# A change to a kernel

A Trainium2 kernel in raw Bass. Each change is traced through the code before it is run; then its result is given, and at the end why.

## The inputs

From the reference program:

~~~python
D_MODEL = 1024
BATCH = 1
SEQ = 256
DEPTH = 1
DEC_BATCH = 8
DEC_SEQ = 1
PAST_LEN = 2048
PAGE_SIZE = 128
POOL_WIDTH = D_MODEL // 2
POOL_GROUPS = 4
POOL_GROUP_DIM = POOL_WIDTH // POOL_GROUPS
POOL_WINDOWS = (2, 4, 8, 16)
POOL_HIST = max(POOL_WINDOWS) - 1
MLSTM_WIDTH = D_MODEL - POOL_WIDTH
MLSTM_HEADS = 4
HEAD_DIM = MLSTM_WIDTH // MLSTM_HEADS
CHUNK = 128
MIX_WIDTH = POOL_WIDTH + MLSTM_WIDTH
IN_COLS = POOL_WIDTH + 4 * MLSTM_WIDTH + 2 * MLSTM_HEADS
N_EXPERTS = 32
TOP_K = 4
D_FF = D_MODEL
SWIGLU_ALPHA = 1.702
SWIGLU_LIMIT = 7.0
MOE_BLOCK = 128
PLE_DIM = 256
DN_ALPHA = (2 * DEPTH) ** 0.25
DN_BETA = (8 * DEPTH) ** -0.25
LN_EPS = 1e-5
F32 = jnp.float32
kernel_name = 'hybrid_pool_mlstm_moe_deepnorm_step'
_drawn_inputs = setup_inputs
def setup_inputs(seed: int = 0) -> dict:
    key = jax.random.key(seed)
    ks = jax.random.split(key, 27)
    def nrm(k, shape, s):
        return s * jax.random.normal(k, shape, F32)
    H, dh = MLSTM_HEADS, HEAD_DIM
    return {
        'x_prompt': nrm(ks[0], (BATCH, SEQ, D_MODEL), 1.0),
        'x_sample': nrm(ks[1], (DEC_BATCH, DEC_SEQ, D_MODEL), 1.0),
        'state_pool': nrm(ks[2], (DEPTH, DEC_BATCH, POOL_HIST, POOL_WIDTH), 1.0),
        'state_mlstm_C': nrm(ks[3], (DEPTH, DEC_BATCH, H, dh, dh), 0.1),
        'state_mlstm_n': nrm(ks[4], (DEPTH, DEC_BATCH, H, dh), 0.1),
        'state_mlstm_m': nrm(ks[5], (DEPTH, DEC_BATCH, H), 0.5),
        'p_prompt': nrm(ks[6], (DEPTH, BATCH, SEQ, PLE_DIM), 1.0),
        'p_sample': nrm(ks[7], (DEPTH, DEC_BATCH, DEC_SEQ, PLE_DIM), 1.0),
        'w_in': nrm(ks[8], (DEPTH, D_MODEL, IN_COLS), D_MODEL ** -0.5),
        'b_i': nrm(ks[9], (DEPTH, H), 0.1),
        'b_f': jax.random.uniform(ks[10], (DEPTH, H), F32, 3.0, 6.0),
        'w_pool': nrm(ks[11], (DEPTH, POOL_GROUPS, POOL_GROUP_DIM, POOL_GROUP_DIM), POOL_GROUP_DIM ** -0.5),
        'pool_scale': 1.0 + nrm(ks[12], (DEPTH, POOL_WIDTH), 0.1),
        'mh_g': 1.0 + nrm(ks[13], (DEPTH, MLSTM_WIDTH), 0.1),
        'w_out': nrm(ks[14], (DEPTH, MIX_WIDTH, D_MODEL), DN_BETA * MIX_WIDTH ** -0.5),
        'ln1_g': 1.0 + nrm(ks[15], (DEPTH, D_MODEL), 0.1),
        'ln1_b': nrm(ks[16], (DEPTH, D_MODEL), 0.02),
        'w_router': nrm(ks[17], (DEPTH, D_MODEL, N_EXPERTS), D_MODEL ** -0.5),
        'b_router': nrm(ks[18], (DEPTH, N_EXPERTS), 0.01),
        'w_mlp1': nrm(ks[19], (DEPTH, N_EXPERTS, D_MODEL, 2 * D_FF), D_MODEL ** -0.5),
        'b_mlp1': nrm(ks[20], (DEPTH, N_EXPERTS, 2 * D_FF), 0.02),
        'w_mlp2': nrm(ks[21], (DEPTH, N_EXPERTS, D_FF, D_MODEL), DN_BETA * D_FF ** -0.5),
        'b_mlp2': nrm(ks[22], (DEPTH, N_EXPERTS, D_MODEL), 0.02),
        'ln2_g': 1.0 + nrm(ks[23], (DEPTH, D_MODEL), 0.1),
        'ln2_b': nrm(ks[24], (DEPTH, D_MODEL), 0.02),
        'w_ple': nrm(ks[25], (DEPTH, PLE_DIM, D_MODEL), DN_BETA * PLE_DIM ** -0.5),
        'w_ple_gate': nrm(ks[26], (DEPTH, D_MODEL, D_MODEL), D_MODEL ** -0.5),
    }
def setup_inputs(seed=0):
    import zlib
    import numpy as np
    out = dict(_drawn_inputs(seed))
    spreads = {}
    factors = {'b_router': 3.347, 'b_mlp1': 8.0, 'b_mlp2': 6.29, 'ln2_b': 2.974}
    for name, (base, spread) in spreads.items():
        noise = np.random.default_rng([zlib.crc32(name.encode()), seed]).standard_normal(out[name].shape)
        drawn = base * np.exp(spread * noise) if base else spread * noise
        out[name] = __import__('jax').numpy.asarray(drawn.astype(out[name].dtype))
    for name, factor in factors.items():
        out[name] = (out[name] * factor).astype(out[name].dtype)
    return out
~~~

## The kernel

This version passes the check below. Parts that the changes do not touch are left out, as marked.

~~~python
from contextlib import ExitStack
import numpy as np
import concourse.bass as bass
from concourse import mybir
F32 = mybir.dt.float32
BF16 = mybir.dt.bfloat16
I32 = mybir.dt.int32
U32 = mybir.dt.uint32
ALU = mybir.AluOpType
ACT = mybir.ActivationFunctionType
AX = mybir.AxisListType
P = 128
D = 1024
# ... lines 14 to 16 left out
TOK = SEQ + SAMPLES
# ... lines 18 to 24 left out
EXPERTS = 32
# ... lines 26 to 28 left out
BLOCK = 64
PASSES = -(-TOK // BLOCK)
STEP = 4
TABLE = PASSES * EXPERTS + 2 * STEP
# ... lines 33 to 44 left out
T_U, T_Q, T_K, T_V, T_O = range(0, 20, 4)
TILES = 20
ORDER = (0, 2, 1)
C_ID, C_CAUSAL, C_BEFORE, C_ONES, C_SLOT = 0, 128, 256, 384, 512
# ... lines 49 to 51 left out
C_LIM = C_CNT + 4 * 16
C_BLK = C_LIM + 4
C_EPS = C_BLK + PASSES
# ... lines 55 to 58 left out
C_END = C_PLACE + TABLE
def constants():
    t = np.zeros((P, C_END), np.float32)
    p = np.arange(P)
    t[:, C_ID:C_ID + P] = np.eye(P)
# ... lines 64 to 73 left out
    t[:, C_BLK:C_BLK + PASSES] = -BLOCK * np.arange(PASSES)
# ... lines 75 to 81 left out
def build(nc, consts, x_prompt, x_sample, state_pool, state_C, state_n, state_m, p_prompt, p_sample,
# ... lines 83 to 86 left out
    with ExitStack() as ctx:
# ... lines 88 to 90 left out
        def sem(name):
            if name not in sems:
                sems[name] = ctx.enter_context(nc.semaphore(name))
            return sems[name]
        ctx.enter_context(nc.allow_non_contiguous_dma(reason="gate columns and small states"))
        ring = sb("ring", [P, SLOTS, SLOT])
        cst = sb("cst", [P, C_END])
# ... lines 98 to 106 left out
        pool_side = sb("pool_side", [P, 4 * P + 2 * (16 + SEQ)])
# ... lines 108 to 119 left out
        bank = [ctx.enter_context(nc.psum_tensor(f"bank{b}", [P, 512], F32)) for b in range(8)]
        def wide(main, at, lo, hi):
            if hi <= 3:
                return main[:, 0:3 * WIDE].rearrange("p (h d) -> p h d", h=3)[:, lo:hi]
            return bank[3][:, at:at + WIDE].unsqueeze(1)
# ... lines 125 to 129 left out
        ident = cst[:, C_ID:C_ID + P]
        ones = cst[:, C_ONES:C_ONES + P]
        eps = cst[:, C_EPS:C_EPS + 1]
# ... lines 133 to 162 left out
        row_terms = cst[:, C_BEFORE:C_BEFORE + 2 * EXPERTS]
        stack4 = cst[:, C_BEFORE + 2 * EXPERTS:C_BEFORE + 3 * EXPERTS]
# ... lines 165 to 205 left out
        pos_table = part(3 * TABLE).rearrange("p (c n) -> p c n", c=3)
# ... lines 207 to 255 left out
        total = xT[:, :, :].rearrange("p k n -> p (k n)")[:, 0:2 * D].rearrange("p (c d) -> p c d", c=2)
# ... lines 257 to 281 left out
        def final(c, n):
            return total[0:n, c, :] if c < 2 else xtok[0:n, 2, :]
# ... lines 284 to 298 left out
        before = [2 if s < 4 else 1 if s < 10 else 0 for s in range(SLOTS)]
        @block.sync
        def _(sp):
# ... lines 302 to 317 left out
            sp.dma_start(cst[:, C_ID + P:C_END], consts[:, C_ID + P:C_END]).then_inc(sem("cst_in"), 16)
# ... lines 319 to 369 left out
            def load_late(u):
                sp.dma_start(late[u], unit_weights(EXPERTS - 2 * STEP, u)).then_inc(sem("late_in"), 16)
# ... lines 372 to 384 left out
            sp.wait_ge(sem("z_ready"), 4)
            sp.dma_start(ln1_row, ln1_g.partition_broadcast(P).rearrange("p o d -> p (o d)"))\
              .then_inc(sem("gamma_in"), 16)
# ... lines 388 to 400 left out
            for n in range(SLOTS, UNITS * STEP, 2):
                sp.wait_ge(sem("units_used"), n - SLOTS + 2)
                load_next(n)
            def load_body(e, done, closing=0):
                for n in range(0, UNITS * STEP, 2):
                    j, u = divmod(n, UNITS)
                    single = closing == 2 and j == STEP - 1 and u in SINGLES
# ... lines 408 to 426 left out
            bodies = EXPERTS // STEP
            last = (bodies - 1) * STEP
            with sp.Fori(1, bodies - 2) as i:
                load_body(i * STEP, i * (STEP * UNITS))
            sp.wait_ge(sem("passes_ready"), 1)
            npass = sp.value_load(extra[0:1, 0:1], min_val=0, max_val=PASSES - 1) + 1
            with sp.If(npass > 1):
                with sp.Fori(1, npass) as b:
                    load_body(last - STEP, b * (EXPERTS * UNITS) - 2 * STEP * UNITS)
                    load_body(last, b * (EXPERTS * UNITS) - STEP * UNITS)
                    with sp.Fori(0, bodies - 2) as i:
                        load_body(i * STEP, b * (EXPERTS * UNITS) + i * (STEP * UNITS))
            sp.nop()
            used = npass * (EXPERTS * UNITS)
            load_body(last - STEP, used - 2 * STEP * UNITS, 1)
            load_body(last, used - STEP * UNITS, 2)
# ... lines 443 to 469 left out
        def _(pe):
            pe.wait_ge(sem("pool_chain"), 2)
            for _ in range(4):
                pe.matmul(bank[7][:, 0:2 * P], blank[:, 0:P], blank, start=True, stop=True)
            for g in range(6):
# ... lines 475 to 478 left out
                for k in range(4):
                    last = pe.transpose(bank[g][:, k * P:k * P + n],
                                        xtok[0:n, c, (4 * half + k) * P:(4 * half + k + 1) * P], ident[0:n, 0:n])
                last.then_inc(sem("xT_ps"), 1)
            pe.wait_ge(sem("xT_done"), 6)
            def project(t):
                b, j = t // 4, t % 4
                if t >= 2:
                    name, count = tile_done(t - 2)
                    pe.wait_ge(sem(name), count)
# ... lines 489 to 500 left out
            def turn_tokens(dst, first_tile, c):
                for h in range(HEADS):
                    last = pe.transpose(dst[:, h * P:(h + 1) * P], proj[:, first_tile + h, c * P:(c + 1) * P], ident)
                return last
            def pool_mix(g):
                pe.wait_ge(sem("z_ready"), g + 1)
# ... lines 507 to 522 left out
            def turn_heads(c):
# ... lines 524 to 526 left out
                for h in range(HEADS):
                    last = pe.transpose(bank[6][:, h * P:(h + 1) * P], hout[:, c, h, :], ident)
# ... lines 529 to 545 left out
            pe.matmul(bank[5][0:HEADS, 0:SEQ], ident[0:2 * HEADS, HEADS:2 * HEADS], gates[:, 0:SEQ],
                      start=True, stop=True)
            pe.matmul(bank[5][0:STATES, SEQ:SEQ + 2], s_spread, cst[0:2 * HEADS, C_KIND:C_KIND + 2],
                      start=True, stop=True).then_inc(sem("gates_ps"), 1)
            pe.wait_ge(sem("hist_in"), 16)
            for g in range(4):
                last = pe.matmul(bank[7][:, g * SAMPLES:(g + 1) * SAMPLES], hist[0:SAMPLES * HIST, g * P:(g + 1) * P],
                                 cst[0:SAMPLES * HIST, C_HIST + g * SAMPLES:C_HIST + (g + 1) * SAMPLES],
# ... lines 554 to 559 left out
            for q in range(7):
                pe.transpose(bank[7][:, 4 * q:4 * q + 4], rows[:, q, :], ident[0:HEADS, 0:HEADS])
# ... lines 562 to 565 left out
            def sample_rows(i):
# ... lines 567 to 571 left out
                pe.transpose(bank[6][0:STATES, i * HD:(i + 1) * HD], scol[:, i, :], ident).then_inc(sem("srow_ps"), 1)
# ... lines 573 to 614 left out
            pe.transpose(bank[6][:, STATES:2 * STATES], srow[:, SV, :], ident[0:STATES, 0:STATES])\
# ... lines 616 to 625 left out
            pe.wait_ge(sem("wsum_ready"), 2)
            pe.matmul(bank[7][:, 0:2 * EXPERTS], ones, row_terms, start=True, stop=False)
            pe.matmul(bank[7][:, EXPERTS:2 * EXPERTS], ones[0:1, :], brout[:, :], start=False, stop=True)\
              .then_inc(sem("wsum_ps"), 1)
            project(19)
            pe.wait_ge(sem("terms_done"), 1)
# ... lines 632 to 637 stand in the diff
                    pe.wait_ge(sem("x1T_done"), 4)
                for k in range(2):
                    kk = 4 + 2 * quarter + k
                    last = pe.transpose(QUARTERS[quarter][:, k * P:k * P + P], xtok[:, 1, kk * P:(kk + 1) * P], ident)
                last.then_inc(sem("x1T_ps"), 1)
            def mix(c, banks, ks, halves=(0, 1)):
# ... lines 644 to 651 left out
            def turn_rows(c, half, ready):
# ... lines 653 to 655 left out
                for k in range(4 if c < 2 else KD):
                    kk = 4 * half + k
                    width = n if c == 2 else P
                    last = pe.transpose(b[:, at + k * width:at + k * width + n],
                                        xtok[0:n, c, kk * P:(kk + 1) * P], ident[0:n, 0:n])
# ... lines 661 to 678 left out
            first, second = (bank[0], bank[1]), (bank[2], bank[5])
            mix(0, first, range(4))
# ... lines 681 to 684 left out
            pe.transpose(bank[7][0:STATES, 0:P], scq, ident).then_inc(sem("scq_ps"), 1)
# ... lines 686 to 688 left out
            mix(0, first, range(4, KD))
            turn_heads(1)
            pe.wait_ge(sem("ct_ready"), 2)
            for h in range(HEADS):
                pe.transpose(bank[4][:, h * P:(h + 1) * P], CT[:, h, 0:HD], ident)
            pe.transpose(bank[3][0:HEADS, 0:P], CT[:, :, HD], ident).then_inc(sem("cfin_ps"), 1)
            pe.wait_ge(sem("sample_heads"), 2)
# ... lines 696 to 701 stand in the diff
                w = ring[:, k // 2, :].rearrange("p (k n) -> p k n", k=2)
                for q in range(4):
                    last = pe.matmul(bank[3][32 * q:32 * q + SAMPLES, 0:256], mixT[:, k, SEQ:TOK],
                                     w[:, k % 2, 256 * q:256 * q + 256], start=(k == 0), stop=(k == KD - 1))
            last.then_inc(sem("mix_ps"), 1)
# ... lines 707 to 710 left out
            router(0, 2)
            turn_rows(2, 0, 3)
            logit_rows(0)
            router(2, 3)
            mix(1, second, range(4, 6), (1,))
# ... lines 716 to 723 stand in the diff
                if a == 1:
                    pe.matmul(bank[3][:, EXPERTS:2 * EXPERTS], before16[0:m, :], mask[0:m, 1, :], start=False, stop=False)
                for c in later:
                    pe.matmul(bank[3][:, c * EXPERTS:(c + 1) * EXPERTS], ones16[0:m, :], mask[0:m, a, :],
                              start=False, stop=False)
# ... lines 729 to 739 left out
            pe.matmul(EARLY_PLACES[:, 0:EXPERTS], before16, mask[:, 0, :], start=False, stop=False)
            pe.matmul(EARLY_PLACES[:, EXPERTS:2 * EXPERTS], ones16, mask[:, 0, :], start=False, stop=False)
            pe.matmul(EARLY_PLACES[:, EXPERTS:2 * EXPERTS], before16[0:SAMPLES, :], mask[0:SAMPLES, 2, :],
                      start=False, stop=True).then_inc(sem("pos_ps"), 1)
            pe.matmul(bank[3][:, 0:3 * EXPERTS], ones16[0:1, :], far_row, start=True, stop=False)
# ... lines 745 to 750 stand in the diff
            pe.wait_ge(sem("mask_ready"), 3)
            count_places(1, ()).then_inc(sem("pos_ps"), 1)
            gather_chunk(2)
            def gather(n):
                for c, (_, m) in enumerate(CHUNKS):
                    for h in range(2):
                        if c < 2:
                            where, rows_ = onehot[0:m, c, 0:BLOCK], xtok[0:m, c, 512 * h:512 * h + 512]
                        else:
                            where, rows_ = onehot16, sample_parts[:, 512 * h:512 * h + 512]
                        last = pe.matmul(bank[2][BLOCK * h:BLOCK * (h + 1), :], where, rows_, start=(c == 0), stop=(c == 2))
                last.then_inc(sem("gathered"), 1)
            def turn_places():
                pe.wait_ge(sem("passes_ready"), 1)
                for c, (t0, n) in enumerate(CHUNKS):
                    last = pe.transpose(bank[3][0:2 * EXPERTS, t0:t0 + n],
                                        places[0:n, c].rearrange("p r e -> p (r e)"), ident[0:n, 0:n])
# ... lines 768 to 784 left out
            def turn_gathered():
                for q in range(4):
                    last = pe.transpose(bank[6][:, q * P:(q + 1) * P], xg_of_pairs[:, q // 2, q % 2, :], ident)
                last.then_inc(sem("xgT_ps"), 1)
            def landed(u, i4, closing):
                s = slot_of(u)
                if closing == 2 and u // UNITS == STEP - 1 and (u % UNITS) // 2 * 2 in SINGLES:
# ... lines 792 to 796 left out
            def later_embedding(i, n):
                pe.wait_ge(sem("hotT_done"), n + 2)
                if i == 0:
                    pe.wait_ge(sem("p_in"), 32)
                    for i_, m in ((0, P), (1, SAMPLES)):
                        for k in range(2):
                            last = pe.transpose(LATER[:, 256 * k + P * i_:256 * k + P * i_ + m],
                                                later_p[0:m, i_, k * P:(k + 1) * P], ident[0:m, 0:m])
# ... lines 805 to 819 left out
            def expert(n, j, closing=0):
                i4 = n - j
                final_one = closing == 2 and j == STEP - 1
# ... lines 823 to 834 left out
                for k in range(KD):
# ... lines 836 to 857 left out
                    if k == 1:
                        pe.wait_ge(sem("out_done"), n + 1)
# ... lines 860 to 866 left out
                if not final_one:
# ... lines 868 to 872 left out
                    emptied = LATER_AT.get((closing, j - 1) if j else (closing - 1, STEP - 1))
# ... lines 874 to 878 left out
                if final_one:
                    for _ in range(2):
                        pe.matmul(bank[2][:, 0:384], ident, xtok[:, 0, 0:384], start=True, stop=True)
                for m in range(4):
                    if m == 0:
                        pe.wait_ge(sem("act_ready"), n * 2 + 2)
                    last = pe.transpose(bank[3][:, m * P:(m + 1) * P], act_out[:, m * P:(m + 1) * P], ident)
                last.then_inc(sem("aT_ps"), 1)
                if not final_one:
# ... lines 888 to 919 left out
            npass = pe.value_load(extra[0:1, 0:1], min_val=0, max_val=PASSES - 1) + 1
            with pe.Fori(0, npass * EXPERTS - 2 * STEP, STEP) as n:
                for j in range(STEP):
                    expert(n + j, j)
            for closing in (1, 2):
                for j in range(STEP):
                    expert(npass * EXPERTS + (closing - 3) * STEP + j, j, closing)
            pe.wait_ge(sem("p_in"), 48)
            pe.wait_ge(sem("h_read"), npass * (2 * EXPERTS) + 1)
            pe.wait_ge(sem("xgT_done"), npass * (EXPERTS * KD))
            for k in range(2):
                last = pe.transpose(P_BANK[:, k * P:(k + 1) * P], ring[:, 5, k * P:(k + 1) * P], ident)
            last.then_inc(sem("pT_ps"), 1)
            pe.wait_ge(sem("out_done"), npass * EXPERTS + 1)
            done = npass * (3 * EXPERTS)
            pe.wait_ge(sem("comb_read"), done + 1)
            pe.wait_ge(sem("hotT_done"), npass * EXPERTS)
            combine(0, (STEP - 1) % 2, LAST_BANKS[0])
            combine(2, (STEP - 1) % 2, LAST_BANKS[2])
            pe.wait_ge(sem("xg_copied"), npass * EXPERTS)
            combine(1, (STEP - 1) % 2, LAST_BANKS[1])
# ... lines 941 to 949 left out
            def turn_x2(c, before):
                n = CHUNKS[c][1]
                for half in range(2):
# ... lines 953 to 955 left out
                    for k in range(4):
                        kk = 4 * half + k
                        last = pe.transpose((bank[7], bank[4])[half][:, k * P:k * P + n],
                                            final(c, n)[:, kk * P:(kk + 1) * P], ident[0:n, 0:n])
# ... lines 960 to 991 left out
        def _(dve):
            counts = {}
            def step(ins, name="dve_chain"):
# ... lines 995 to 997 left out
            TT = dve.tensor_tensor
            TS = dve.tensor_scalar
            STT = dve.scalar_tensor_tensor
            def over(col, shape):
                return col.to_broadcast(shape)
# ... lines 1003 to 1015 left out
            def more(ins, name="dve_chain"):
                counts[name] = counts.get(name, 0) + 1
                ins.then_inc(sem(name), 1)
            empty_tile(0)
            dve.wait_ge(sem("cst_in"), 16)
            step(dve.tensor_copy(before16, cst[:, C_BEFORE:C_BEFORE + P]))
            more(dve.tensor_copy(ones16, ones))
            step(dve.tensor_reduce(stack4, ident.rearrange("p (q e) -> p e q", q=4), AX.X, ALU.add), "spread_ready")
            more(dve.memset(far_row, FAR))
            more(dve.memset(mask, 0.0))
            dve.wait_ge(sem("gates_done"), 2)
            step(TT(s_spread.rearrange("g (b h) -> g b h", h=HEADS),
                    gates[:, SEQ:TOK].unsqueeze(2).to_broadcast([2 * HEADS, SAMPLES, HEADS]),
                    cst[0:2 * HEADS, C_HEAD:C_HEAD + STATES].rearrange("g (b h) -> g b h", h=HEADS), ALU.mult),
# ... lines 1030 to 1038 left out
            for c in range(2):
                s = slice(c * P, (c + 1) * P)
                step(dve.tensor_tensor_scan(cumf[:, s], ones[0:HEADS, :], logf[:, s], 0.0, ALU.mult, ALU.add))
                step(TT(rows[:, ROW_G + c, :], gates[0:HEADS, s], cumf[:, s], ALU.subtract))
# ... lines 1043 to 1045 left out
                step(TT(m2 if c else m1, cumf[:, e:e + 1], runmax[:, e:e + 1], ALU.add))
                step(TS(nlast[:, c:c + 1], runmax[:, e:e + 1], -1.0, None, ALU.mult))
                step(TT(rows[:, ROW_EMT + c, :], cumf[:, s], runmax[:, s], ALU.add))
                step(TT(maxdiag[c], runmax[:, s].unsqueeze(1).to_broadcast([HEADS, HEADS, P]),
                        ident[0:HEADS, 0:HEADS].unsqueeze(2).to_broadcast([HEADS, HEADS, P]), ALU.mult),
# ... lines 1051 to 1054 left out
            step(TS(ddiag, ident[0:HEADS, 0:HEADS], rows[:, ROW_SC, P - 1:P], None, ALU.mult), "rows_ready")
# ... lines 1056 to 1061 left out
            for c in range(2):
                dve.wait_ge(sem("scores_ps"), c + 1)
                for h in range(HEADS):
                    g0 = 4 * (ROW_G + c) + h
                    more(TS(decayed[:, c, h, :], bank[2 + c][:, h * P:(h + 1) * P], gcol[:, g0:g0 + 1], 0.0,
                            ALU.subtract, ALU.max), "lag_ready")
            def sample_columns(i):
                more(dve.tensor_copy(scol[:, i, :].rearrange("p (b h) -> p b h", h=HEADS),
# ... lines 1070 to 1073 left out
            step(TT(bsrc[0:2 * EXPERTS, :], bsrc[0:2 * EXPERTS, :], bias_parts[0:2 * EXPERTS, :], ALU.subtract),
# ... lines 1075 to 1083 left out
            step(TT(s_col[S_INTER], s_col[S_M0], s_col[S_LF], ALU.add))
            step(TT(s_col[S_M], s_col[S_INTER], i_, ALU.max))
            step(TS(s_col[S_NM], s_col[S_M], -1.0, None, ALU.mult), "s_m_ready")
            dve.wait_ge(sem("bias_cast"), 2)
            step(TT(bsrc[0:EXPERTS, :], bsrc[0:EXPERTS, :], bias_parts[0:EXPERTS, :], ALU.subtract), "bias_rest")
# ... lines 1089 to 1092 left out
            for c in range(2):
                dve.wait_ge(sem("decay_act"), c + 1)
                more(TT(decayed[:, c], decayed[:, c], cst[:, C_CAUSAL:C_CAUSAL + P].unsqueeze(1)
                        .to_broadcast([P, HEADS, P]), ALU.mult))
# ... lines 1097 to 1101 left out
            step(dve.tensor_tensor_reduce(srow[:, SPROD, :], srow[:, SQ, :], srow[:, SK, :], 1.0, 0.0, ALU.mult, ALU.add,
                                          s_col[S_QK]))
            step(dve.tensor_tensor_reduce(srow[:, SPROD, :], srow[:, SQ, :], srow[:, SN, :], 1.0, 0.0, ALU.mult, ALU.add,
                                          s_col[S_NQ]))
            dve.wait_ge(sem("s_exp_done"), 3)
            step(TT(s_col[S_T], s_col[S_QK], s_col[S_DW], ALU.mult))
            step(STT(s_col[S_DEN], s_col[S_NQ], s_col[S_SC], s_col[S_T], ALU.mult, ALU.add))
            step(TS(srow[:, SPROD, :], srow[:, SK, :], s_col[S_DW], None, ALU.mult))
            step(STT(srow[:, SN, :], srow[:, SN, :], s_col[S_SC], srow[:, SPROD, :], ALU.mult, ALU.add), "srow_ready")
            step(TS(sdiag, ident[0:STATES, 0:STATES], s_col[S_SC], None, ALU.mult), "sdiag_ready")
            for c in range(2):
                dve.wait_ge(sem("scores_ps"), c + 3)
                more(TT(decayed[:, c], decayed[:, c], bank[4 + c][:, :].rearrange("p (h t) -> p h t", h=HEADS),
# ... lines 1115 to 1122 left out
            step(dve.tensor_reduce(scq, qb, AX.X, ALU.add), "scq_ready")
            dve.wait_ge(sem("wr_ready"), 1)
            more(dve.tensor_reduce(row_terms[:, 0:EXPERTS], wrout[:, :, :].rearrange("p k e -> p e k"), AX.X, ALU.add),
                 "wsum_ready")
            more(dve.tensor_reduce(row_terms[:, EXPERTS:2 * EXPERTS], wbeta.rearrange("p k e -> p e k"), AX.X, ALU.add),
                 "wsum_ready")
            dve.wait_ge(sem("tok_ps"), 3)
            more(dve.memset(vtok[:, :, :, HD:WIDE], 1.0))
            step(dve.tensor_copy(vtok[:, 0, :, 0:HD], bank[2][:, :].rearrange("p (h d) -> p h d", h=HEADS)))
            dve.engine_nop().then_inc(sem("vtok_done"), 1)
            step(TT(vweighted, vtok[:, 0], gcol[:, 4 * ROW_WK:4 * ROW_WK + 4].unsqueeze(2)
                    .to_broadcast([P, HEADS, WIDE]), ALU.mult), "vw_ready")
# ... lines 1135 to 1137 left out
            for lo, hi in HEAD_SETS:
                more(dve.tensor_copy(CT[:, lo:hi, :], wide(bank[4], M0, lo, hi)))
                more(dve.tensor_copy(hout[:, 0, lo:hi], wide(bank[2], V0, lo, hi)[:, :, 0:HD]))
                more(dve.tensor_copy(den[:, lo:hi], wide(bank[2], V0, lo, hi)[:, :, HD]))
            dve.wait_ge(sem("dve_chain"), counts["dve_chain"])
            dve.engine_nop().then_inc(sem("num_done"), 1)
            more(dve.engine_nop(), "ct_ready")
            dve.wait_ge(sem("vtok_done"), 2)
            step(TT(vweighted, vtok[:, 1], gcol[:, 4 * ROW_WK + 4:4 * ROW_WK + 8].unsqueeze(2)
                    .to_broadcast([P, HEADS, WIDE]), ALU.mult), "vw_ready")
            def head(c, num, dsum):
                e0 = 4 * (ROW_EMT + c)
                step(STT(den2, dsum, -1.0, dsum, ALU.mult, ALU.max))
                step(TT(den2, den2, gcol[:, e0:e0 + 4], ALU.max))
                step(dve.reciprocal(den2, den2))
                step(TT(hout[:, c], num, den2.unsqueeze(2).to_broadcast([P, HEADS, P]), ALU.mult))
                for h in range(HEADS):
                    more(dve.bn_stats(h_bn[:, h, :], hout[:, c, h, :]))
                dve.wait_ge(sem("dve_chain"), counts["dve_chain"])
                for h in range(HEADS):
                    more(dve.bn_aggr(h_mv[:, h, :], h_bn[:, h, :]), "h_mv_ready")
                dve.wait_ge(sem("h_mv_ready"), counts["h_mv_ready"])
                step(TT(hout[:, c], hout[:, c], h_mv[:, :, 0:1].to_broadcast([P, HEADS, P]), ALU.subtract))
                dve.wait_ge(sem("h_rstd"), c + 1)
                step(dve.reciprocal(h_rstd, h_rstd))
                step(TT(hout[:, c], hout[:, c], h_rstd.unsqueeze(2).to_broadcast([P, HEADS, P]), ALU.mult),
# ... lines 1164 to 1177 left out
            for lo, hi in HEAD_SETS:
                inter = wide(bank[2], I1, lo, hi)
                more(TT(hout[:, 1, lo:hi], inter[:, :, 0:HD],
                        sc1[:, lo:hi].unsqueeze(2).to_broadcast([P, hi - lo, P]), ALU.mult))
                more(TT(den[:, lo:hi], inter[:, :, HD], sc1[:, lo:hi], ALU.mult))
            dve.wait_ge(sem("dve_chain"), counts["dve_chain"])
            for lo, hi in HEAD_SETS:
                inner = wide(bank[5], V1, lo, hi)
                more(TT(hout[:, 1, lo:hi], hout[:, 1, lo:hi], inner[:, :, 0:HD], ALU.add))
                more(TT(den[:, lo:hi], den[:, lo:hi], inner[:, :, HD], ALU.add))
            dve.wait_ge(sem("dve_chain"), counts["dve_chain"])
            dve.engine_nop().then_inc(sem("num_done"), 1)
            head(1, hout[:, 1], den)
            mix_heads(0)
            step(TT(CT, CT, dec_b.unsqueeze(2).to_broadcast([P, HEADS, WIDE]), ALU.mult))
            for lo, hi in HEAD_SETS:
                more(TT(CT[:, lo:hi, :], CT[:, lo:hi, :], wide(bank[4], M1, lo, hi), ALU.add))
            dve.wait_ge(sem("dve_chain"), counts["dve_chain"])
            step(dve.engine_nop(), "ct_ready")
            dve.wait_ge(sem("scq_ps"), 1)
            step(TS(srow[:, SCQ, :], bank[7][0:STATES, 0:P], s_col[S_SC], None, ALU.mult))
            step(STT(srow[:, SY, :], srow[:, SV, :], s_col[S_QK], srow[:, SCQ, :], ALU.mult, ALU.add))
            step(STT(s_col[S_T], s_col[S_DEN], -1.0, s_col[S_DEN], ALU.mult, ALU.max))
            step(TT(s_col[S_T], s_col[S_T], s_col[S_EMT], ALU.max))
# ... lines 1202 to 1215 left out
            def half_stats(c, half, x):
                n = CHUNKS[c][1]
                if c != 1:
                    more(dve.bn_stats(row_bn[c][0:n, 6 * half:6 * half + 6], x))
                else:
                    for i in range(x.shape[-1] // 256):
                        piece = 2 * half + i
                        more(dve.bn_stats(row_bn[1][:, 6 * piece:6 * piece + 6], x[:, 256 * i:256 * i + 256]))
            def moments(c, name):
                n = CHUNKS[c][1]
                width = 24 if c == 1 else 12
                dve.wait_ge(sem("dve_chain"), counts["dve_chain"])
                more(dve.bn_aggr(row_mv[c][0:n, :], row_bn[c][0:n, 0:width]), name)
            def ln1_scale(i, c):
# ... lines 1230 to 1234 left out
                more(STT(row_term[0:n, c, :], row_terms[0:n, 0:EXPERTS], ln1_shift[c][0:n, :],
                         row_terms[0:n, EXPERTS:2 * EXPERTS], ALU.mult, ALU.add))
            def residual(c, half, b):
                x = xtok[:, c, 512 * half:512 * half + 512]
                step(STT(x, x, ALPHA, b[:, :], ALU.mult, ALU.add), "rows_summed")
                half_stats(c, half, x)
            def residual_quarter(quarter):
                x = xtok[:, 1, 512 + 256 * quarter:768 + 256 * quarter]
                step(STT(x, x, ALPHA, bank[5][:, 256 * quarter:256 * quarter + 256], ALU.mult, ALU.add), "rows_summed")
            def route(i):
                c = ORDER[i]
                n = CHUNKS[c][1]
                dve.wait_ge(sem("dve_chain"), counts["dve_chain"])
                dve.wait_ge(sem("logits_ps"), i + 1)
                step(STT(logits[0:n, c, :], logits_bank[c][0:n, P:P + EXPERTS], row_rstd[c][0:n, :], row_term[0:n, c, :],
                         ALU.mult, ALU.add))
# ... lines 1251 to 1253 left out
                step(TT(oh4[0:n], cst[0:n, C_EXP:C_EXP + EXPERTS].unsqueeze(1).to_broadcast([n, TOPK, EXPERTS]),
                        idx4[0:n, :].unsqueeze(2).to_broadcast([n, TOPK, EXPERTS]), ALU.is_equal))
                with nc.allow_low_precision(reason="a sum of zeros and at most one one"):
                    step(dve.tensor_reduce(mask[0:n, c, :], oh4[0:n].rearrange("p k e -> p e k"), AX.X, ALU.add),
                         "mask_ready")
            def peak_of(i):
                c = ORDER[i]
                n = CHUNKS[c][1]
                more(TS(peak[0:n, c:c + 1], top[0:n, c, 0:1], -1.0, None, ALU.mult), "top_ready")
            def gates_of(i):
                c = ORDER[i]
                n = CHUNKS[c][1]
                dve.wait_ge(sem("top_exp"), i + 1)
                step(dve.tensor_tensor_reduce(weight[0:n, c, :], weight[0:n, c, :], mask[0:n, c, :], 1.0, 0.0, ALU.mult,
                                              ALU.add, gate_sum[0:n, c, 0:1]))
                step(dve.reciprocal(gate_sum[0:n, c, 1:2], gate_sum[0:n, c, 0:1]), "gate4_ready")
# ... lines 1270 to 1275 left out
            step(dve.memset(pos_table, FAR))
# ... lines 1277 to 1279 left out
            step(STT(x, x, ALPHA, mix2, ALU.mult, ALU.add), "rows_summed")
# ... lines 1281 to 1291 left out
            for quarter in range(2):
                more(dve.bn_stats(row_bn[1][:, 12 + 6 * quarter:18 + 6 * quarter],
                                  xtok[:, 1, 512 + 256 * quarter:768 + 256 * quarter]))
            moments(1, "row_mv")
            first = pos_table[:, :, 0:EXPERTS]
            def place_rows(c):
                counted = bank[3][:, EXPERTS:2 * EXPERTS] if c == 1 else EARLY_PLACES[:, EXPERTS * c // 2:EXPERTS * c // 2 + EXPERTS]
                more(STT(first[:, c], mask[:, c], -FAR, counted, ALU.mult, ALU.add))
            def first_hot(c):
                return TT(onehot[:, c], cst[:, C_SLOT:C_SLOT + BLOCK], pos_table[:, c, 0:1].to_broadcast([P, BLOCK]),
# ... lines 1302 to 1306 left out
            dve.wait_ge(sem("dve_chain"), counts["dve_chain"])
            more(first_hot(0))
            more(first_hot(2), "onehot_ready")
# ... lines 1310 to 1312 left out
            dve.wait_ge(sem("dve_chain"), counts["dve_chain"])
            first_hot(1).then_inc(sem("onehot_ready"), 1)
            def one_hot(n, parity):
                if n is not None:
                    TT(onehot[:, 0:2], cst[:, C_SLOT:C_SLOT + BLOCK].unsqueeze(1).to_broadcast([P, 2, BLOCK]),
                       pos_table[:, 0:2, bass.ds(n, 1)].to_broadcast([P, 2, BLOCK]), ALU.is_equal)\
                      .then_inc(sem("onehot_ready"), 1)
                    TT(onehot16, cst[0:3 * 32, C_SLOT:C_SLOT + BLOCK],
                       pos_table[0:3 * 32, 2, bass.ds(n, 1)].to_broadcast([3 * 32, BLOCK]), ALU.is_equal)\
# ... lines 1322 to 1324 left out
                dve.tensor_copy(sel[:, parity, :], cst[0:3 * EXPERTS, bass.ds(n + C_SEL, 1)]
                                .to_broadcast([3 * EXPERTS, P])).then_inc(sem("onehot_ready"), 1)
            def hot_turned(n, parity):
                dve.wait_ge(sem("hotT_ps"), n + 1)
                TS(hotT[:, parity, :], bank[5][:, 0:TOK], cst[:, bass.ds(n + C_PLACE, 1)], None, ALU.is_equal)\
                  .then_inc(sem("hotT_done"), 1)
            def turned(n):
                dve.wait_ge(sem("xgT_ps"), n + 1)
                for k in range(KD):
                    q, h = k % 4, k // 4
                    TS(xgT[:, q, h, :], bank[6][:, :].rearrange("p (q h s) -> p q h s", q=4, h=2)[:, q, h, :],
                       ln1_rows_of_pairs[:, 0, 4 * h + q:4 * h + q + 1], ln1_rows_of_pairs[:, 1, 4 * h + q:4 * h + q + 1],
                       ALU.mult, ALU.add).then_inc(sem("xgT_done"), 1)
            def accumulate(c, n, ins_bank):
                if c < 2:
                    for h in range(2):
                        s = slice(512 * h, 512 * h + 512)
                        ins = STT(total[:, c, s], ins_bank[h][:, :], gate_table[:, c, bass.ds(n, 1)], total[:, c, s],
                                  ALU.mult, ALU.add)
                else:
                    for h in range(2):
                        s = slice(P * h, P * h + P)
# ... lines 1347 to 1354 stand in the diff
                dve.wait_ge(sem("out_done"), n + 1)
                if j == 0:
                    dve.wait_ge(sem("sample_moved"), 7)
                if not final_one:
                    one_hot(n + 1, (j + 1) % 2)
                dve.wait_ge(sem("comb_ps"), n * 3 + 3)
                accumulate(2, n, (bank[7], bank[4]))
                for q in range(2):
                    if q == 0:
                        dve.wait_ge(sem("first_half"), n + 1)
                    else:
                        dve.wait_ge(sem("units_used"), n * UNITS + 8)
                    hb = bank[q][:, :].rearrange("p (f two) -> p two f", two=2)
                    dve.wait_ge(sem("act_ready"), n * 2 + q)
                    TS(glu, hb[:, 0, :], LIMIT, None, ALU.min).then_inc(sem("halves_ready"), 1)
                    TS(lin, hb[:, 1, :], LIMIT, -LIMIT, ALU.min, ALU.max).then_inc(sem("halves_ready"), 1)
                    dve.wait_ge(sem("halves_ready"), n * 4 + 2 * q + 2)
                    STT(lin, lin, 1.0, glu, ALU.add, ALU.mult).then_inc(sem("h_read"), 1)
                    dve.wait_ge(sem("h_read"), n * 2 + q + 2)
                    dve.wait_ge(sem("sig_ready"), n * 2 + q + 1)
                    TT(act_out.rearrange("p (a q x) -> p q x a", a=4, q=2)[:, q], lin.rearrange("p (x a) -> p x a", a=4),
                       sig.rearrange("p (x a) -> p x a", a=4), ALU.mult).then_inc(sem("act_ready"), 1)
                if not final_one:
                    hot_turned(n + 1, (j + 1) % 2)
                    turned(n + 1)
                dve.wait_ge(sem("comb_read"), n * 3 + 4)
            dve.wait_ge(sem("dve_chain"), counts["dve_chain"])
            dve.engine_nop().then_inc(sem("h_read"), 1)
            dve.engine_nop().then_inc(sem("comb_read"), 1)
            more(dve.tensor_copy(places, first.unsqueeze(2).to_broadcast([P, 3, 2, EXPERTS])))
            step(dve.tensor_reduce(gsum[:, 0:1], bank[3][:, 3 * EXPERTS:4 * EXPERTS], AX.X, ALU.max))
            step(TS(idx4, cst[:, C_LIM:C_LIM + 4], gsum[:, 0:1], None, ALU.is_lt))
            step(dve.tensor_reduce(gsum[:, 1:2], idx4, AX.X, ALU.add))
            dve.wait_ge(sem("dve_chain"), counts["dve_chain"])
            step(dve.tensor_copy(extra[:, :], gsum[:, 1:2]), "passes_ready")
            one_hot(None, 0)
            def begin_sum(dst, c, name):
                n = CHUNKS[c][1]
                step(STT(dst, xtok[0:n, c, :], ALPHA, ln1_row[0:n, :], ALU.mult, ALU.mult), name)
            more(dve.memset(sample_sum, 0.0))
            dve.wait_ge(sem("pos_ps"), 3)
            step(dve.tensor_copy(place_parts, bank[3][0:2 * EXPERTS, 0:TOK]))
            lower = slice(EXPERTS, 2 * EXPERTS)
# ... lines 1398 to 1424 stand in the diff
                expert(npass * EXPERTS - STEP + j, j, j == STEP - 1)
            done = npass * (3 * EXPERTS)
            def last_sum(c):
                for half in range(2):
                    s = slice(512 * half, 512 * half + 512)
                    step(STT(total[:, c, s], LAST_BANKS[c][half][:, :], gate_table[:, c, bass.ds(npass * EXPERTS, 1)],
                             total[:, c, s], ALU.mult, ALU.add))
                    half_stats(c, half, total[:, c, s])
                dve.engine_nop().then_inc(sem("comb_read"), 1)
            def normalise(i, c):
# ... lines 1435 to 1437 left out
                for s in (slice(0, 512), slice(512, 1024)):
                    x = final(c, n)[:, s]
                    z = x if c < 2 else sample_row[:, s]
                    more(TS(x, z, row_mv[c][0:n, 0:1], row_rstd[c][0:n, :], ALU.subtract, ALU.mult), "ln2_ready")
            def affine(i, c):
# ... lines 1443 to 1448 left out
                step(TT(x, x, ring[0:n, 15, 0:D], ALU.mult))
                step(TT(x, x, ring[0:n, 15, D:2 * D], ALU.add))
            def output(c, s, sig, embedded, rows=None):
# ... lines 1452 to 1455 left out
                step(TT(gate, gate, (ring[0:n, c, :] if rows is None else rows)[:, s], ALU.mult))
                step(TT(final(c, n)[:, s], final(c, n)[:, s], gate, ALU.add), "y_done")
# ... lines 1458 to 1462 left out
            accumulate(2, npass * EXPERTS, LAST_BANKS[2])
# ... lines 1464 to 1481 left out
        def _(act):
            act.dma_start(ident, consts[:, C_ID:C_ID + P]).then_inc(sem("x_in0"), 16)
# ... lines 1484 to 1590 left out
            def turned_rows(c, half, count):
# ... lines 1592 to 1594 left out
                act.wait_ge(sem("x1T_ps"), count)
# ... lines 1596 to 1607 left out
            def top_exp(i):
                c = ORDER[i]
                n = CHUNKS[c][1]
                act.wait_ge(sem("top_ready"), i + 1)
                act.activation(weight[0:n, c, :], logits[0:n, c, :], ACT.Exp, bias=peak[0:n, c:c + 1])\
                   .then_inc(sem("top_exp"), 1)
# ... lines 1614 to 1627 left out
                act.dma_start(eout[BLOCK * half:BLOCK * half + 1, :], ln1_b[0:1, 512 * half:512 * half + 512])\
                   .then_inc(sem("ln1_in"), 16)
            ln1_rows(1, 2, 3)
            turned_rows(1, 0, 4)
            turned_quarter(0)
            turned_quarter(1)
# ... lines 1634 to 1639 stand in the diff
                if i == 0:
                    act.wait_ge(sem("pT_ps"), 1)
                    act.copy(later_pT, LATER[:, :].rearrange("p (k n) -> p k n", k=2)[:, :, 0:P + SAMPLES])\
                       .then_inc(sem("pT_done"), 1)
                elif i < 3:
                    act.wait_ge(sem("ple_ps"), i)
# ... lines 1646 to 1649 left out
            def expert(n, j, closing=0):
                final_one = closing == 2 and j == STEP - 1
                for q in range(2):
                    act.wait_ge(sem("halves_ready"), n * 4 + 2 * q + 1)
                    act.activation(sig, glu, ACT.Sigmoid, scale=SIG).then_inc(sem("sig_ready"), 1)
                if not final_one:
                    act.wait_ge(sem("gathered"), n + 2)
                    act.copy(hist_mix[:, 0:512], bank[2][:, :]).then_inc(sem("xg_copied"), 1)
                act.wait_ge(sem("aT_ps"), n + 1)
                act.copy(aT, bank[3][:, :].rearrange("p (m s) -> p m s", m=4)).then_inc(sem("aT_done"), 1)
                act.wait_ge(sem("units_used"), n * UNITS + UNITS)
                act.copy(eout, bank[4][:, :]).then_inc(sem("out_done"), 1)
                if (closing, j) in LATER_AT:
                    later_embedded(LATER_AT[closing, j])
# ... lines 1664 to 1681 stand in the diff
            for q in range(1, 4):
                act.copy(gate_table[32 * q:32 * q + SAMPLES, 2, :], gate_table[0:SAMPLES, 2, :])\
                   .then_inc(sem("sample_moved"), 1)
            act.wait_ge(sem("sample_moved"), 7)
            act.wait_ge(sem("passes_ready"), 1)
            npass = act.value_load(extra[0:1, 0:1], min_val=0, max_val=PASSES - 1) + 1
            with act.Fori(0, npass * EXPERTS - 2 * STEP, STEP) as n:
                for j in range(STEP):
                    expert(n + j, j)
            for closing in (1, 2):
                for j in range(STEP):
                    expert(npass * EXPERTS + (closing - 3) * STEP + j, j, closing)
# ... lines 1694 to 1713 left out
            def opened(c, i, count):
                act.wait_ge(sem("gate_ps"), count)
# ... lines 1716 to 1722 left out
            act.wait_ge(sem("comb_read"), npass * (3 * EXPERTS) + 3)
# ... lines 1724 to 1742 left out
        def _(pool):
# ... lines 1744 to 1752 left out
            for g, w in enumerate(WINDOWS):
                u = proj[:, T_U + g, :]
                name, count = tile_done(T_U + g)
                pool.wait_ge(sem(name), count)
                step(pool.tensor_copy(window[:, 0, 16:], u[:, 0:SEQ]))
                src, shift = 0, 1
                while shift < w:
                    step(pool.tensor_tensor(window[:, 1 - src, 16:], window[:, src, 16:],
                                            window[:, src, 16 - shift:16 + SEQ - shift], ALU.add))
                    src, shift = 1 - src, 2 * shift
                first = window[:, src, 16:32]
                step(pool.tensor_tensor(first, first, cst[:, C_CNT + 16 * g:C_CNT + 16 * g + 16], ALU.mult))
# ... lines 1765 to 1767 left out
                step(pool.tensor_tensor(hs, hs, u[:, SEQ:TOK], ALU.add))
# ... lines 1769 to 1774 left out
                pool.engine_nop().then_inc(sem("z_ready"), 1)
# ... lines 1776 to 1783 left out
            pool.engine_nop().then_inc(sem("scq_parts"), 1)
            pool.wait_ge(sem("wrout_in"), 96)
            pool.wait_ge(sem("hist_done"), 1)
            step(pool.tensor_tensor(wbeta, wrout[:, :, :],
                                    ln1_cols[:, 1, :].unsqueeze(2).to_broadcast([P, KD, EXPERTS]), ALU.mult))
            step(pool.tensor_tensor(wrout[:, :, :], wrout[:, :, :],
                                    ln1_cols[:, 0, :].unsqueeze(2).to_broadcast([P, KD, EXPERTS]), ALU.mult))
            pool.engine_nop().then_inc(sem("wr_ready"), 1)
            pool.wait_ge(sem("sbc_done"), 1)
            by_states(Cst, Cst, scol[:, 0, :].unsqueeze(2).to_broadcast([P, STATES, HD]), ALU.mult)
            pool.wait_ge(sem("sbc_done"), 2)
            pool.wait_ge(sem("kb_in"), 16)
            by_states(kb, kb, scol[:, 1, :].unsqueeze(2).to_broadcast([P, STATES, HD]), ALU.mult)
            by_states(Cst, Cst, kb, ALU.add)
            pool.engine_nop().then_inc(sem("Cnew_done"), 1)
# ... lines 1799 to 1810 left out
            pool.engine_nop().then_inc(sem("gates_table"), 1)
# ... lines 1812 to 1815 left out
            pool.engine_nop().then_inc(sem("sum_cleared"), 1)
            rows_ = xtok[0:SAMPLES, 2, :]
            pool.wait_ge(sem("sample_begun"), 4)
# ... lines 1819 to 1824 left out
            for i, c in enumerate(ORDER):
                n = CHUNKS[c][1]
                table = gate_table[0:n, c, 1:1 + PASSES * EXPERTS].rearrange("p (b e) -> p b e", b=PASSES)
                pool.wait_ge(sem("gate4_ready"), i + 1)
                step(pool.tensor_scalar(table, weight[0:n, c, :].unsqueeze(1).to_broadcast([n, PASSES, EXPERTS]),
                                        gate_sum[0:n, c, 1:2], None, ALU.mult))
            pool.engine_nop().then_inc(sem("gates_table"), 1)
            pool.wait_ge(sem("total_ready"), 2)
# ... lines 1833 to 1852 left out
~~~

## The check

Each version is built for the chip and then run in the instruction-level simulator with its race detector on. The run must end, and the outputs must be finite and agree with the reference within bounds. A version can fail by a data race, a semaphore race, a deadlock, NaN or inf, wrong values, a read of memory that it has not written, or a refusal by the build. The simulator fills memory that was never written with NaN and refuses most reads of bytes that still belong to an earlier tile.

## Change 1, to the kernel above

~~~diff
--- before.py
+++ after.py
@@ -632,6 +632,9 @@
             for g in range(4):
                 last = pe.transpose(bank[7][0:HIST + SAMPLES, g * P:(g + 1) * P], ukeep[:, g, :], ident)
             last.then_inc(sem("cfin_ps"), 1)
+            def idle_products(where, count):
+                for _ in range(count):
+                    pe.matmul(where[:, 0:2 * P], ident, cst[:, C_ID:C_ID + 2 * P], start=True, stop=True)
             def turn_quarter(quarter):
                 pe.wait_ge(sem("rows_summed"), 5 + quarter)
                 if quarter:
@@ -696,6 +699,7 @@
             pe.transpose(bank[7][:, P:P + STATES], srow[:, SY, :], ident[0:STATES, 0:STATES])\
               .then_inc(sem("scq_ps"), 1)
             pe.wait_ge(sem("hT_done"), 2)
+            idle_products(bank[6], 2)
             pe.wait_ge(sem("shT_done"), 1)
             pe.wait_ge(sem("cfin_done"), 3)
             for k in range(KD):
@@ -716,8 +720,10 @@
             turn_rows(1, 0, 4)
             logit_rows(1)
             mix(1, second, range(6, KD), (1,))
+            idle_products(bank[2], 1)
             turn_quarter(0)
             turn_quarter(1)
+            idle_products(bank[2], 1)
             router(1, 6)
             def count_places(a, later):
                 m = CHUNKS[a][1]
@@ -745,6 +751,7 @@
             count_places(0, (1,))
             count_places(2, (1,))
             logit_rows(2)
+            idle_products(bank[5], 2)
             pe.wait_ge(sem("ln1_ready"), 4)
             pe.wait_ge(sem("onehot_ready"), 1)
             gather_chunk(0)
@@ -1347,8 +1354,12 @@
                         ins = STT(sample_sum[:, s], ins_bank[h][:, 0:P], gate_table[:, 2, bass.ds(n, 1)], sample_sum[:, s],
                                   ALU.mult, ALU.add)
                 ins.then_inc(sem("comb_read"), 1)
-            def expert(n, j, final_one=False):
+            def expert(n, j, final_one=False, first=False):
                 for c in range(2):
+                    if first and c == 1:
+                        for i in range(3):
+                            gates_of(i)
+                        begin_sum(total[:, 1, :], 1, "total_ready")
                     dve.wait_ge(sem("comb_ps"), n * 3 + 1 + c)
                     accumulate(c, n, (bank[7], bank[4]))
                 dve.wait_ge(sem("gathered"), n + 1)
@@ -1398,27 +1409,27 @@
             step(TT(place_parts[lower, :], bank[3][lower, 0:TOK], place_parts[lower, :], ALU.subtract), "places_split")
             dve.wait_ge(sem("small_out"), 16 * SMALL_OUTS)
             turned(0)
-            for c in range(3):
-                more(TT(pos_table[:, c, EXPERTS:PASSES * EXPERTS].rearrange("p (b e) -> p b e", b=PASSES - 1),
-                        first[:, c, :].unsqueeze(1).to_broadcast([P, PASSES - 1, EXPERTS]),
-                        cst[:, C_BLK + 1:C_BLK + PASSES].unsqueeze(2).to_broadcast([P, PASSES - 1, EXPERTS]), ALU.add))
+            hot_turned(0, 0)
             dve.wait_ge(sem("gamma_in"), 16)
+            begin_sum(total[:, 0, :], 0, "total_ready")
+            for i in range(3):
+                peak_of(i)
             dve.wait_ge(sem("dve_chain"), counts["dve_chain"])
             for q in range(4):
                 groups = [a.rearrange("b (h q j) -> b q h j", h=2, q=4)[:, q] for a in (xtok[0:SAMPLES, 2, :], ln1_row[0:SAMPLES, :])]
                 more(STT(sample_sum[32 * q:32 * q + SAMPLES, :].rearrange("b (h j) -> b h j", h=2), groups[0], ALPHA,
                          groups[1], ALU.mult, ALU.mult), "sample_begun")
-            for i in range(3):
-                peak_of(i)
-            hot_turned(0, 0)
-            begin_sum(total[:, 0, :], 0, "total_ready")
-            for i in range(3):
-                gates_of(i)
-            begin_sum(total[:, 1, :], 1, "total_ready")
+            for c in range(3):
+                more(TT(pos_table[:, c, EXPERTS:PASSES * EXPERTS].rearrange("p (b e) -> p b e", b=PASSES - 1),
+                        first[:, c, :].unsqueeze(1).to_broadcast([P, PASSES - 1, EXPERTS]),
+                        cst[:, C_BLK + 1:C_BLK + PASSES].unsqueeze(2).to_broadcast([P, PASSES - 1, EXPERTS]), ALU.add),
+                     "pos_spread" if c == 2 else "dve_chain")
+            dve.wait_ge(sem("gates_table"), 1)
+            for j in range(STEP):
+                expert(j, j, first=(j == 0))
             dve.wait_ge(sem("passes_ready"), 1)
             npass = dve.value_load(extra[0:1, 0:1], min_val=0, max_val=PASSES - 1) + 1
-            dve.wait_ge(sem("gates_table"), 1)
-            with dve.Fori(0, npass * EXPERTS - STEP, STEP) as n:
+            with dve.Fori(STEP, npass * EXPERTS - STEP, STEP) as n:
                 for j in range(STEP):
                     expert(n + j, j)
             for j in range(STEP):
@@ -1634,6 +1645,7 @@
             ln1_root(2, 1)
             parts_out(2)
             ln1_rows(2, 1, 6)
+            act.nop().then_inc(sem("out_done"), 1)
             act.wait_ge(sem("ln1_ready"), 4)
             act.copy(part_high, xtok[0:SAMPLES, 2, :]).then_inc(sem("part_cast"), 1)
             def later_embedded(i):
@@ -1664,18 +1676,17 @@
             act.wait_ge(sem("gathered"), 1)
             act.copy(hist_mix[:, 0:512], bank[2][:, :]).then_inc(sem("xg_copied"), 1)
             warm = stat[:, 57:58]
-            act.wait_ge(sem("sample_begun"), 4)
+            for i in range(3):
+                top_exp(i)
+            act.wait_ge(sem("pos_spread"), 1)
             for q in range(1, 3):
                 act.copy(pos_table[32 * q:32 * q + SAMPLES, 2, :], pos_table[0:SAMPLES, 2, :])\
                    .then_inc(sem("sample_moved"), 1)
-            for i in range(3):
-                top_exp(i)
             act.wait_ge(sem("part_rest"), 1)
             act.copy(part_mid, xtok[0:SAMPLES, 2, :]).then_inc(sem("part_cast"), 1)
             act.wait_ge(sem("part_cast"), 2)
             act.copy(sample_parts[32:32 + SAMPLES, :], part_mid).then_inc(sem("sample_moved"), 1)
             act.activation(warm, eps, ACT.Sigmoid)
-            act.nop().then_inc(sem("out_done"), 1)
             act.wait_ge(sem("part_rest"), 2)
             act.copy(sample_parts[0:SAMPLES, :], part_high).then_inc(sem("sample_moved"), 1)
             act.wait_ge(sem("gates_table"), 2)
~~~

### Trace

1. The diff, hunk by hunk.
- PE: new `idle_products(where, count)`, a closed matmul (`start=True, stop=True`) into `where[:, 0:256]`, reading `ident` and `cst[:, 0:256]`.
- PE: two into bank 6 after `hT_done` 2. One into bank 2 before `turn_quarter(0)` and one after `turn_quarter(1)`. Two into bank 5 after `logit_rows(2)`.
- DVE `expert` gets `first`. Before `c == 1` it runs three `gates_of` and `begin_sum(total[:, 1, :], ...)`.
- DVE prologue: `hot_turned(0, 0)`, `begin_sum` of chunk 0 and the peaks go first, then `sample_begun`, then the `pos_table` spread, whose last write raises the new `pos_spread`. Experts 0 to 3 are peeled before `value_load`; the loop starts at STEP.
- ACT: the `out_done` nop moves up. `top_exp` comes before the `pos_table` copies, which now wait for `pos_spread` instead of `sample_begun` 4.

2. Bank 6. Is it still being read? `turn_heads` writes it and `pe.wait_ge(sem("hT_done"), 2)` stands directly before the idle products. The printed later writer is `turn_gathered`, on the same engine, with MATMULs in program order. The earlier sample transposes into bank 6 have readers in omitted lines, so their release cannot be followed here. `shT_done` is waited after the idle products, but its source is `bank[7][:, P:P+STATES]`, another bank.

3. Bank 2. Its last printed use here is half 0 of chunk 1, read by `residual`, which raises `rows_summed`. `turn_rows(1, 0, 4)` stands before the idle product with argument 4, and its wait line is omitted. The accumulation open just before is `mix(1, second, ..., (1,))`, half 1, hence `second[1]` = bank 5. The Trainium skill's PSUM page says `first_mm` clears the bits of its own bank only, so bank 5 keeps its sum. `QUARTERS` is omitted; were it bank 2, the second idle product would overwrite it. No printed line puts it there. The next content is the gather with `start=(c == 0)`.

4. Bank 5. `residual_quarter` reads it with `rows_summed` reaching 6, and `turn_quarter(1)` waits for 5 + 1 = 6 before these products. Counts in progress stand in `bank[3]`. The banks of `EARLY_PLACES` and `logits_bank` are omitted, so a clash there can be neither shown nor excluded. `hot_turned` reads bank 5 only after `hotT_ps`, raised by later PE work.

5. Operands of the idle products. All fp32, K = 128, M = 128, N = 256, inside one bank: legal. Columns 128 to 255 are C_CAUSAL, loaded by SP under `cst_in`; the printed reuse of constants starts at C_BEFORE = 256. PE itself reads constants such as `C_KIND` and `C_HIST` much earlier in its stream. Transitively, `scores_ps` 3, `decayed` and the heads all follow DVE's `cst_in` wait. The bytes are finite and written.

6. DVE trip counts. For npass = 1: peeled 0..3, loop from 4 below 28, then 28..31, which is 32 experts. For npass = 2: 4 below 60, then 60..63. PE and ACT still run 0 below npass*32 - 8 plus two closing groups, the same total. With plain integers, waits at n = 0 include `comb_ps` 1, 2, 3, `gathered` 1, `out_done` 1; `bass.ds` with an integer was already used by `hot_turned(0, 0)`.

7. Can expert 0 deadlock? It waits `comb_ps` 1 before the gates. PE needs `passes_ready` (raised earlier by DVE), `xgT_done` from `turned(0)` and `out_done` 1; all precede. Then `gates_of(0)` waits `top_exp` 1; ACT needs `gathered` 1 and `top_ready` 1..3, all raised before the experts. ACT then waits `pos_spread` 1, also before. Pool gets `sample_begun` 4 before expert 0 and `gate4_ready` 3 from the three `gates_of`. ACT's seven moves (2 + 1 + 1 + 3) follow `gates_table` 2. DVE asks for `sample_moved` 7 only after the gates. No cycle among the printed waits.

8. Does `hot_turned(0, 0)` moved up wait on something DVE gives later? It needs `hotT_ps` 1. `places_split` and `passes_ready` come before it; the PE lines for the first turning are partly omitted. Nothing printed ties them to `top_ready`, `sample_begun` or the spread.

9. Is `gate_table` read too early? Accumulates 0 and 1 of n = 0 read column 0; the gates go to `1:1 + PASSES * EXPERTS`, and `gates_table` 1 is still waited before the peel. The accumulates first read column 1 at n = 1, after `sample_moved` 7 in expert 0. ACT reaches 7 only past its `gates_table` 2. Closed, with the chunk 2 copies included.

10. Sums. `total[:, 0]` is made by `begin_sum` after `gamma_in`, whose wait is still ahead of it. `total[:, 1]` is made between accumulates 0 and 1, each begun through `step`; `step`'s body is omitted, but its use elsewhere is to wait for its own increment. `sample_sum` is written under `sample_begun`; `accumulate(2, 0)` follows `sample_moved` 7, reached through Pool's wait for `sample_begun` 4 and `part_rest`. The cleared `sample_sum` is covered by the `dve_chain` wait before the four STTs.

11. `pos_table`. The c = 2 spread raises `pos_spread` on completion; ACT waits 1 and copies rows 0:8 to 32 and 64. Columns 0:32 were completed before earlier chain waits. DVE reads the moved rows in `one_hot(1, 1)` after `sample_moved` 7. Spreads c = 0, 1 count in `dve_chain`; the first `step` of `gates_of` uses that chain, so they are complete before column 32 is ever read. `one_hot(1..4)` reads columns below 32. `pos_spread` has one increment and one wait value: no semaphore ambiguity.

12. The nop. A nop does not prove that ACT's earlier work is complete. What did `out_done` 1 protect? The old one followed `part_cast` 2. PE separately waits `ln1_ready` 4 before `gather_chunk(0)`, and `xg_copied` gates the turned rows. `eout` is first rewritten by ACT after `units_used` 8. If `part_mid` shared bytes with `eout`, the first combine could meet its write; the allocation is omitted and no printed line says so. Later increments add one per expert, so the counts n + 1 are unchanged.

13. ACT's lost `sample_begun` wait. `part_mid` is copied from xtok after `part_rest` 1, which Pool raises behind its own `sample_begun` 4. `top_exp` writes `weight`, read by `gates_of` after `top_exp`. `glu` and `sig` come later in expert 0.

14. `value_load` on DVE now runs after expert 3; `extra` has no printed writer after `passes_ready`.

15. Weighing. The riskiest new access is the gate and sample-position reading inside a peeled expert 0, closed by `dve.wait_ge(sem("sample_moved"), 7)`. The residual risk lies in hidden PSUM banks for the idle products and in the earlier `out_done`; a clash there would be a race. The printed lines show no fault, so a pass is forecast.

Verdict before the run: it passes the check (chance of passing: 70 in 100).

### Result

The version passed the check.

## Why change 1 passed

A near version failed with a data race:

~~~text
RaceCondition: Single-core race (core 0)
READ(pool_side) without proper synchronization with prior op WRITE(pool_side) that updates gamma_in to 16, but this READ only waited on gamma_in >= 0. The prior op is SDMA packets on HWDGE queue of SP (qSPDynamicHW) engines 0,1,2,3,4,5,6,7,8,9,10,11,12,13,14,15 (#50 on engine 0).
Prior Instruction I-121 :  SP DMACopy wait:S[z_ready]>=4 out=[dt.float32@pool_side_set:[[1056, 128], [1, 1024]]] in=[dt.float32@in_ln1_g_set:[[0, 128], [1, 1024]]] queue=qSPDynamicHW mode=Copy oob_is_err=True cce_op=AluOpType.bypass single_packet=False ant_dge_precooked=True  update:S[gamma_in]+=16
[cut]
~~~

From that version to this one:

~~~diff
--- before.py
+++ after.py
@@ -1411,8 +1411,8 @@
             turned(0)
             hot_turned(0, 0)
+            dve.wait_ge(sem("gamma_in"), 16)
             begin_sum(total[:, 0, :], 0, "total_ready")
             for i in range(3):
                 peak_of(i)
-            dve.wait_ge(sem("gamma_in"), 16)
             dve.wait_ge(sem("dve_chain"), counts["dve_chain"])
             for q in range(4):
@@ -1423,6 +1423,6 @@
                 more(TT(pos_table[:, c, EXPERTS:PASSES * EXPERTS].rearrange("p (b e) -> p b e", b=PASSES - 1),
                         first[:, c, :].unsqueeze(1).to_broadcast([P, PASSES - 1, EXPERTS]),
-                        cst[:, C_BLK + 1:C_BLK + PASSES].unsqueeze(2).to_broadcast([P, PASSES - 1, EXPERTS]), ALU.add))
-            dve.engine_nop().then_inc(sem("pos_spread"), 1)
+                        cst[:, C_BLK + 1:C_BLK + PASSES].unsqueeze(2).to_broadcast([P, PASSES - 1, EXPERTS]), ALU.add),
+                     "pos_spread" if c == 2 else "dve_chain")
             dve.wait_ge(sem("gates_table"), 1)
             for j in range(STEP):
~~~

The easiest place to break was the moved `begin_sum(total[:, 0, :], 0, "total_ready")`. It reads `ln1_row`, which SP fills by DMA with `.then_inc(sem("gamma_in"), 16)`. DVE must therefore pass `dve.wait_ge(sem("gamma_in"), 16)` first, and in this version that wait stands directly before the call. In the kernel before the change the same wait stood further ahead of both `begin_sum` calls.

The near version called `begin_sum` and the three `peak_of` first and waited afterwards. The message reports a READ of `pool_side` that had waited only for `gamma_in >= 0`, against the I-121 DMA of `ln1_g`. It cuts off before naming the reader. It is the `begin_sum` of chunk 0, since that is the only read of `ln1_row` among the lines that the moved wait stopped covering. The other difference, how `pos_spread` is raised, touches neither `gamma_in` nor `ln1_row`.

The deciding rule is in the Trainium skill's DMA page: only the full increment of 16 shows that the data has landed. The message applies the same rule. The later readers, the four `sample_begun` operations and the `begin_sum` of chunk 1 inside expert 0, follow the wait on the same engine in both versions.

The peeled experts hold because the gates and chunk 1's sum precede the second accumulate, and `sample_moved` 7 precedes `one_hot(1, 1)`.

The trace in hindsight. Step 10 decided it: chunk 0's sum comes "after `gamma_in`, whose wait is still ahead of it", exactly the line the near version misplaced, though step 15 ranked another access as riskiest.

Step 7 is false in "ACT's seven moves (2 + 1 + 1 + 3) follow `gates_table` 2": only the last three follow that wait, and the first four precede it.

Step 12 is false in "after `units_used` 8": ACT's copy into `eout` waits for `n * UNITS + UNITS`, which is `UNITS` at n = 0, a value in the left-out lines. The 8 belongs to DVE's wait `n * UNITS + 8`.

Steps 2, 3, 4, 5, 8 and 12 leaned on left-out banks, waits or allocations. Step 13's claim about where Pool raises `part_rest` is a guess. The pass settles for the simulator the doubts about the idle products' banks and the earlier `out_done`; nothing was run on a chip.

To carry over. When a read of a DMA-filled buffer is moved earlier on an engine, check that the engine's wait for that DMA's full count moves ahead of it too. Here that is `gamma_in` 16 before the first read of `ln1_row`.
